# A change to a kernel

A Trainium2 kernel in raw Bass. Each change is traced through the code before it is run; then its result is given, and at the end why.

## The inputs

From the reference program:

~~~python
D_MODEL = 1024
BATCH = 1
SEQ = 256
DEPTH = 1
DEC_BATCH = 1
DEC_SEQ = 1024
PAST_LEN = 128
N_ATT_HEADS = 16
N_KV_GROUPS = 4
ATT_HEAD_DIM = D_MODEL // N_ATT_HEADS
ATT_WIDTH = N_ATT_HEADS * ATT_HEAD_DIM
KV_WIDTH = N_KV_GROUPS * ATT_HEAD_DIM
WINDOW = 128
BLOCK = 128
N_MLSTM_HEADS = 4
MLSTM_WIDTH = D_MODEL
MLSTM_HEAD_DIM = MLSTM_WIDTH // N_MLSTM_HEADS
CHUNK = 128
FORGET_BIAS = 3.0
D_FF = 2816
CONV_WIDTH = 3
EPS = 1e-6
SPLIT_SIZES = (ATT_WIDTH, KV_WIDTH, KV_WIDTH,
               MLSTM_WIDTH, MLSTM_WIDTH, MLSTM_WIDTH, MLSTM_WIDTH,
               2 * N_MLSTM_HEADS, 2 * N_MLSTM_HEADS, 2 * D_MODEL)
IN_WIDTH = int(sum(SPLIT_SIZES))
SPLIT_POINTS = tuple(int(c) for c in np.cumsum(SPLIT_SIZES)[:-1])
kernel_name = "hybrid_bidir_mlstm_swa_encoder"
F32 = jnp.float32
_drawn_inputs = setup_inputs
def setup_inputs(seed: int = 0) -> dict:
    key = jax.random.key(seed)
    ks = jax.random.split(key, 20)
    nrm = lambda k, shape, s: jax.random.normal(k, shape, F32) * s
    gain = lambda k, n: 1.0 + nrm(k, (DEPTH, n), 0.05)
    return {
        "x_prompt": nrm(ks[0], (BATCH, SEQ, D_MODEL), 1.0),
        "x_sample": nrm(ks[1], (DEC_BATCH, DEC_SEQ, D_MODEL), 1.0),
        "pre_mix_norm": gain(ks[2], D_MODEL),
        "w_in": nrm(ks[3], (DEPTH, D_MODEL, IN_WIDTH), D_MODEL ** -0.5),
        "b_in": nrm(ks[4], (DEPTH, IN_WIDTH), 0.02),
        "attn_sink": nrm(ks[5], (DEPTH, N_ATT_HEADS), 0.5),
        "mlstm_norm": gain(ks[6], MLSTM_WIDTH),
        "w_att_branch": nrm(ks[7], (DEPTH, ATT_WIDTH, D_MODEL), ATT_WIDTH ** -0.5),
        "w_mlstm_branch": nrm(ks[8], (DEPTH, MLSTM_WIDTH, D_MODEL), MLSTM_WIDTH ** -0.5),
        "w_out": nrm(ks[9], (DEPTH, D_MODEL, D_MODEL), D_MODEL ** -0.5),
        "post_mix_norm": gain(ks[10], D_MODEL),
        "pre_ffn_norm": gain(ks[11], D_MODEL),
        "w_ffn_up": nrm(ks[12], (DEPTH, D_MODEL, 2 * D_FF), D_MODEL ** -0.5),
        "ffn_conv_w": nrm(ks[13], (DEPTH, CONV_WIDTH, D_FF), CONV_WIDTH ** -0.5),
        "ffn_conv_b": nrm(ks[14], (DEPTH, D_FF), 0.02),
        "w_ffn_down": nrm(ks[15], (DEPTH, D_FF, D_MODEL), D_FF ** -0.5),
        "post_ffn_norm": gain(ks[16], D_MODEL),
    }
def setup_inputs(seed=0):
    import zlib
    import numpy as np
    out = dict(_drawn_inputs(seed))
    spreads = {}
    factors = {'attn_sink': 7.523, 'ffn_conv_b': 4.97}
    for name, (base, spread) in spreads.items():
        noise = np.random.default_rng([zlib.crc32(name.encode()), seed]).standard_normal(out[name].shape)
        drawn = base * np.exp(spread * noise) if base else spread * noise
        out[name] = __import__('jax').numpy.asarray(drawn.astype(out[name].dtype))
    for name, factor in factors.items():
        out[name] = (out[name] * factor).astype(out[name].dtype)
    return out
~~~

## The kernel

This version passes the check below. Parts that the changes do not touch are left out, as marked.

~~~python
import numpy as np
import concourse.bass as bass
from concourse import mybir
F32 = mybir.dt.float32
F32R = mybir.dt.float32r
ALU = mybir.AluOpType
ACT = mybir.ActivationFunctionType
AX = mybir.AxisListType
P = 128
D = 1024
KT = D // P
SEQ_A, SEQ_B = 256, 1024
T = SEQ_A + SEQ_B
NB = T // P
NB_A = SEQ_A // P
HEADS = 4
DH = 256
HD = 64
QPG = 4
FF = 2816
FT = FF // P
# ... lines 22 to 33 left out
U_B = 1 + HEADS * (M_UNITS + A_UNITS)
# ... lines 35 to 40 left out
FA = 16
# ... lines 42 to 44 left out
B_DOWNB = B_UPB + 2 * (FT - FA)
B_END = B_DOWNB + KT
S_AT = [3 * P * r for r in range(4)]
COLS_AT = 9
# ... lines 49 to 55 stand in the diff
def a_steps(h):
    return LAST_STEPS if h == HEADS - 1 else A_STEPS
def a_after(h):
# ... lines 59 to 69 left out
TURN_BANK = [6, 7, 5]
# ... lines 71 to 129 left out
    last = [("if", 0, 2)]
# ... lines 131 to 142 left out
    last = {}
# ... lines 144 to 148 left out
        last[bank] = (eng, count[eng])
    return out, count
GROUPS, GROUP_COUNT = group_tables()
def branch_last(p):
    return max(i for i, (u, _) in enumerate(BRANCH) if u == p % KT) + NBR * (p // KT)
def lin(f, h):
    if isinstance(h, int):
        return f(h)
    a, b = f(0), f(1)
    assert f(2) == 2 * b - a
    return h * (b - a) + a if b != a else a
def build(nc, w, xt, cols, bvo, sink, outs):
# ... lines 161 to 170 left out
    rows_d = nc.dram_tensor("rows_scratch", (4, 8, T), F32).ap()
# ... lines 172 to 174 left out
    def at(name, off, shape, dt=F32):
        return nc.alloc_sbuf_tensor_at(name, shape, dt, offset=base + off)
    unit_h = at("unit_h", 0, [P, SLOTS, KT, P], F32R)
    unit_l = at("unit_l", 20480, [P, SLOTS, KT, P], F32R)
    unit_raw = at("unit_raw", 20480, [P, SLOTS, KT, P])
    ht_h = at("ht_h", 40960, [P, KT, T], F32R)
# ... lines 181 to 212 stand in the diff
    o_ld = [at("o_ld_even", 205536, [P, 2, DH]), at("o_ld_odd", 207584, [P, 2, DH])]
    y_st = at("y_st", 209632, [P, 2, 2, P])
    small = at("small", 211680, [P, 64])
# ... lines 216 to 220 left out
    xs = at("xs", 143360, [P, KT, T])
    sq_x = at("sq_x", 81920, [P, KT, T])
# ... lines 223 to 260 left out
    ps = nc.alloc_psum_tensor("ps", [P, 8, 512], F32)
    def sem(name):
        return nc.alloc_semaphore(name)
# ... lines 264 to 281 left out
    ev_dve = sem("dense_evac_dve")
# ... lines 283 to 300 left out
    m_um = sem("m_rows_masked")
    m_x = sem("m_exp")
    m_sc = sem("m_scores_and_keys_turned")
# ... lines 304 to 310 stand in the diff
    m_c = [sem("m_state_fwd"), sem("m_state_bwd")]
    m_ol = [sem("m_o_loaded_even"), sem("m_o_loaded_odd")]
# ... lines 313 to 323 left out
    a_ql = sem("a_query_lo")
# ... lines 325 to 402 left out
    def bank_free(eng, key_of, h):
# ... lines 404 to 407 left out
        eng.wait_ge(s, lin(lambda k: GROUPS[key_of(k)][4][1], h))
# ... lines 409 to 417 left out
    def chunk_of(d, i):
        return i if d == 0 else NB - 1 - i
    def fresh(d, i):
        c = chunk_of(d, i)
        lo, hi = seq_of(c)
        return c == (lo if d == 0 else hi - 1)
    def updates(d, i):
        return i + 1 < NB and not fresh(d, i + 1)
    def updates_to(d, i):
# ... lines 427 to 432 stand in the diff
        return (6, 12)[i % 2]
    def tcol(q, d, h, c):
        return tokcol[:, q, bass.ds(h * NB + (d * HEADS * NB + c), 1)]
    ctx_block = nc.Block()
    with ctx_block as block:
        @block.sync
        def _(sp):
# ... lines 440 to 442 left out
            def load(unit_of, h):
                n1 = unit_of(1 if not isinstance(h, int) else h)
                slot = n1 % SLOTS
                if n1 >= SLOTS:
                    sp.wait_ge(d_done, lin(lambda k: GROUPS[LAST_GROUP[unit_of(k) - SLOTS]][0] + 1, h))
                sp.dma_start(unit_raw[:, slot], w[bass.ds(lin(unit_of, h), 1)]
                             .rearrange("o p (k c) -> (o p) k c", c=P)).then_inc(s_unit[slot], 16)
            def store_gate(k, h):
                for c, (a, b) in enumerate(CHUNKS):
                    pos = k * 3 + c
                    sp.wait_ge(ev_act, lin(lambda hh: GROUPS[("A", hh, pos)][3], h))
# ... lines 454 to 460 left out
            def m_loads(h, gates_h):
                for k in range(M_UNITS):
                    load(lambda hh, k=k: m_unit(hh + 1, k), h)
                    if k == 0:
                        store_gate(3, h)
# ... lines 466 to 471 stand in the diff
                for k in range(A_UNITS):
                    load(lambda hh, k=k: a_unit(hh, k), h)
# ... lines 474 to 488 left out
            sp.dma_start(bias_vo[:], bvo[0:1, :].to_broadcast([P, 2 * DH])).then_inc(s_bvo, 16)
            m_first[4]()
            m_first[5]()
            sp.wait_ge(ev_dve, GROUPS[("if", 0, 2)][3])
# ... lines 493 to 662 left out
        def _(pool):
# ... lines 664 to 675 left out
            def take(unit_of, h):
# ... lines 677 to 682 left out
                for k in range(0, KT, 2):
                    last = nc.gpsimd.tensor_tensor(unit_l[:, slot, k:k + 2], unit_raw[:, slot, k:k + 2],
# ... lines 685 to 692 left out
            def take_rest(n):
                slot = n % SLOTS
                pool.drain()
                for k in range(0, KT, 2):
                    last = nc.gpsimd.tensor_tensor(unit_l[:, slot, k:k + 2], unit_raw[:, slot, k:k + 2],
                                                   unit_h[:, slot, k:k + 2].bitcast(F32), ALU.subtract)
                last.then_inc(s_split, 1)
            def take_low(n):
                pool.wait_ge(s_wh, n)
                step = 2 if n < SLOTS else KT
                for k in range(0, KT, step):
                    last = nc.gpsimd.tensor_tensor(unit_l[:, n % SLOTS, k:k + step], unit_raw[:, n % SLOTS, k:k + step],
# ... lines 705 to 712 left out
            nc.gpsimd.tensor_tensor(unit_h[:, 0, :, low], unit_raw[:, 0, :, low], unit_h[:, 0, :, low].bitcast(F32),
                                    ALU.subtract).then_inc(s_split, 1)
            for n in range(1, 1 + M_UNITS):
                take_low(n)
            def mask_rows(i, h):
                pool.wait_ge(m_bw[i % 2], lin(lambda k: 16 * (5 * k + i // 2 + 1), h))
                nc.gpsimd.tensor_tensor(bw[:, i % 2, :, 0], bw[:, i % 2, :, 0], mask[:], ALU.add).then_inc(m_um, 1)
            def scale_queries(i, h):
                if i > 1:
                    pool.wait_ge(m_nd, lin(lambda k: NB * k + i, h))
                for d in range(2):
                    if not fresh(d, i):
                        c = chunk_of(d, i)
                        last = nc.gpsimd.tensor_tensor(qw[:, d], mq_t[:, :, c * P:(c + 1) * P],
# ... lines 727 to 761 stand in the diff
                        take(lambda k, u=A_TAKE.index(i) + 2: a_unit(k, u), h)
                if h == HEADS - 1:
                    take(lambda k: a_unit(k, A_UNITS - 1), h)
# ... lines 765 to 788 left out
            for p in range(B_UP0, B_END):
                pool.wait_ge(s_wh, high_of(p))
                slot = (U_B + p) % SLOTS
                for k in range(0, KT, 2):
                    last = nc.gpsimd.tensor_tensor(unit_l[:, slot, k:k + 2], unit_raw[:, slot, k:k + 2],
# ... lines 794 to 826 left out
        def halves_act(act):
# ... lines 828 to 906 left out
            for k in range(KT):
                act.wait_ge(s_used, used(B_DOWN0 + 3 * k + 2))
                unit_hi_b(act, B_DOWN0 + 3 * k + 4)
                dst = (cv, fs)[k % 2][:, 0:W0]
# ... lines 911 to 930 left out
            for k in range(KT):
                act.wait_ge(s_used, used(B_DOWNA + 2 * k + 1))
                dst = (cv, fs)[k % 2]
# ... lines 934 to 966 left out
        def _(act):
# ... lines 968 to 1003 left out
            def evac_m(g, h, shift=0):
                a, b = CHUNKS[g % 3]
                u = g // 3
                dst = (mq_t if u < 2 else mk_t)[:, u % 2, a:b]
# ... lines 1008 to 1066 left out
            def load_rows(i, h, shift=0):
                a, b = [(4 * d + h + shift) * NB + chunk_of(d, i) for d in range(2)]
                act.dma_start(bw[:, i % 2].rearrange("p d q t -> p d (q t)"),
                              uw_d.rearrange("(o n) q t -> o n (q t)", o=1)[:, a:b + 1:b - a]
                              .to_broadcast([P, 2, 2 * P])).then_inc(m_bw[i % 2], 16)
# ... lines 1072 to 1079 left out
            def evac_a(g, h):
                a, b = CHUNKS[g % 3]
                u = kinds(h)[g // 3]
                if u < 4:
                    if g >= 2:
                        act.wait_ge(s_gs[g % 2], lin(lambda k: 16 * (6 * k + g // 2), h))
                    evac(lambda k: ("A", k, g), h, g_st[:, g % 2, 0:b - a],
                         hc[:, HC_G + u:HC_G + u + 1]).then_inc(ev_act, 1)
                elif u < 6:
                    evac(lambda k: ("A", k, g), h, aq_t[:, u - 4, a:b], hc[:, HC_AQ + u - 4:HC_AQ + u - 3]
                         ).then_inc(ev_act, 1)
                else:
                    if g % 3 == 0:
                        act.wait_ge(m_nd, lin(lambda k: NB * (k + 1), h))
                    for r in range(2):
                        evac(lambda k: ("A", k, g), h, kk_t[r * HD:(r + 1) * HD, a:b],
                             hc[0:HD, HC_AKV:HC_AKV + 1], rows=slice(0, HD))
                    evac(lambda k: ("A", k, g), h, av_t[HD:P, a:b], hc[HD:P, HC_AKV:HC_AKV + 1],
                         rows=slice(HD, P)).then_inc(ev_act, 1)
# ... lines 1099 to 1105 left out
                     ).then_inc(ev_act, 1)
            def exponents(i, h):
                act.wait_ge(m_um, lin(lambda k: NB * k + i + 1, h))
# ... lines 1109 to 1117 stand in the diff
                nc.scalar.activation(mk_t.rearrange("p e (c t) -> p c e t", t=P)[:, i:NB - i:NB - 1 - 2 * i],
                                     ps[:, 7, :].rearrange("p (c e t) -> p c e t", c=2, e=2),
                                     ACT.Copy).then_inc(m_ev, 1)
# ... lines 1121 to 1146 stand in the diff
                        load_o(i + 2, h)
                for g in a_after(h):
                    evac_a(g, h)
                if dense:
# ... lines 1151 to 1157 left out
            def load_o(i, h):
                if i > 6:
                    act.wait_ge(m_ss, lin(lambda k: 5 * k + i - 6, h))
                for s in range(2):
                    act.wait_ge(s_os[s], lin(lambda k: 16 * 5 * (k + 1), h))
                for d in range(2):
                    act.dma_start(o_ld[i % 2][:, d, :], zo[bass.ds(h, 1), chunk_of(d, i)]
                                  .rearrange("o p t -> (o p) t")).then_inc(m_ol[i % 2], 16)
            def rstd(i, h):
                act.wait_ge(m_ss, lin(lambda k: 5 * k + i - 4, h))
                nc.scalar.activation(small[:, 8:10], small[:, gsum(i):gsum(i) + 2], ACT.Ln, bias=eps_col, scale=0.25 / DH)
                act.drain()
                nc.scalar.activation(small[:, 10:12], small[:, 8:10], ACT.Exp, scale=-0.5)
                act.drain()
                for d in range(2):
                    c = chunk_of(d, i)
                    last = nc.scalar.activation(h_acc[:, c], h_acc[:, c], ACT.Copy, scale=small[:, 10 + d:11 + d])
                last.then_inc(m_yn, 1)
            def finish_y(i, h):
                act.wait_ge(m_y, lin(lambda k: 5 * k + i - 4, h))
                if i > 5:
                    act.wait_ge(s_ym, lin(lambda k: 32 * (5 * k + i - 5), h))
                for dt in range(2):
                    last = nc.scalar.activation(y_st[:, dt], ps[:, 7, 256 * dt:256 * dt + 256]
                                                .rearrange("p (c t) -> p c t", c=2), ACT.Copy,
                                                scale=hc[:, HC_MLN + dt:HC_MLN + dt + 1])
                last.then_inc(m_ye, 1)
                act.wait_ge(m_ye, lin(lambda k: 5 * k + i - 4, h))
                for d in range(2):
                    c = chunk_of(d, i)
                    act.dma_start(ym_d.rearrange("(h e p) t -> h p e t", e=2, p=P)
                                  [bass.ds(h, 1), :, :, c * P:(c + 1) * P].rearrange("o p e t -> (o p) e t"),
                                  y_st[:, :, d, :]).then_inc(s_ym, 16)
# ... lines 1191 to 1312 left out
        def _(dve):
# ... lines 1314 to 1332 left out
            def if_sum(c):
                a, b = CHUNKS[c]
                rows = slice(0, 4 * HEADS)
                dve.wait_ge(s_ifl, c + 1)
                V.scalar_tensor_tensor(r_if[rows, a:b], ps[rows, GROUPS[("if", 0, c)][1], 0:b - a],
                                       colt[rows, C_IF:C_IF + 1], r_if[rows, a:b], ALU.add, ALU.add).then_inc(ev_dve, 1)
            def evac_vo(blk, h, shift=0):
                dve.wait_ge(d_done, lin(lambda k: GROUPS[("M", k + shift, 12 + blk)][0] + 1, h))
                if blk == 0:
                    dve.wait_ge(s_bvo, lin(lambda k: 16 * (k + shift + 1), h))
                if blk >= 2:
# ... lines 1344 to 1349 stand in the diff
                                ALU.add).then_inc(ev_dve, 1)
            for c, (a, b) in enumerate(CHUNKS):
# ... lines 1352 to 1354 left out
                if c == 1:
                    dve.wait_ge(s_cstp, 1)
                    V.scalar_tensor_tensor(absrel[:], absrel[:], -1.0, absrel[:], ALU.mult, ALU.max)
# ... lines 1358 to 1360 left out
                    V.tensor_tensor(absrel[:], absrel[:], y_st.rearrange("p a b t -> p (a b t)")[:, 0:3 * P], ALU.max)
                dve.wait_ge(s_rs, c + 1)
                for k in range(KT + 1):
                    if k < KT:
                        V.scalar_tensor_tensor(xs[:, k, a:b], xs[:, k, a:b], colt[:, C_PRE + k:C_PRE + k + 1],
                                               ps[:, 2 + c, 0:b - a], ALU.mult, ALU.mult).then_inc(s_xn, 1)
                    if k:
                        dve.wait_ge(s_xh, c * KT + k)
# ... lines 1369 to 1375 stand in the diff
            V.memset(r_mp[0:36], 0.0)
            dve.drain()
# ... lines 1378 to 1385 left out
            V.scalar_tensor_tensor(r_b[0:36], r_f[0:36], -1.0, r_f[0:36], ALU.mult, ALU.max).then_inc(p_abs, 1)
# ... lines 1387 to 1415 left out
            V.tensor_tensor(r_b[0:36].rearrange("p (c t) -> p c t", t=P),
                            r_li[0:36].rearrange("p (c t) -> p c t", t=P),
                            ulast[0:36].unsqueeze(2).to_broadcast([36, NB, P]), ALU.add)
            V.tensor_scalar(r_m[0:36], r_m[0:36], -1.0, None, ALU.mult).then_inc(p_args, 1)
            for blk in range(3, NB):
                if blk == COLS_AT:
                    dve.wait_ge(p_col, 1)
                    V.tensor_copy(tokcol[:], ps[:, 2, 0:320].rearrange("p (q r) -> p q r", q=4)).then_inc(p_tc, 1)
                evac_vo(blk, 0)
            def weights(i, h):
                if i < NB // 2:
# ... lines 1427 to 1433 stand in the diff
                dve.wait_ge(m_cu[d], lin(lambda k: 8 * k + updates_to(d, i), h))
                if i == 0 and h:
                    dve.wait_ge(s_ya, 16 * NB * h)
                src = ps[:, 5:7, 0:DH + 1]
                if fresh(d, i):
                    last = V.tensor_copy(c_st[:, d], src)
                else:
                    last = V.scalar_tensor_tensor(
                        c_st[:, d], c_st[:, d], decay[:, bass.ds(h * NB + (d * HEADS * NB + chunk_of(d, i)), 1)], src,
                        ALU.mult, ALU.add)
                last.then_inc(m_c[d], 1)
            def normalise_h(i, h):
# ... lines 1446 to 1453 left out
                for d in range(2):
# ... lines 1455 to 1457 left out
                    else:
                        last = V.scalar_tensor_tensor(h_acc[:, ch[d]], ps[:, 3 + d, 0:DH], small[:, 2 + d:3 + d],
                                                      h_acc[:, ch[d]], ALU.mult, ALU.add)
                last.then_inc(m_h, 1)
            def gated(i, h):
# ... lines 1463 to 1469 left out
                for d in range(2):
                    last = V.scalar_tensor_tensor(o[:, d], h_acc[:, ch[d]], 1.0, h_acc[:, ch[d]],
                                                  ALU.mult, ALU.mult, accum_out=small[:, gsum(i) + d:gsum(i) + d + 1])
                last.then_inc(m_ss, 1)
            def mlstm(h, dense):
                dve.drain()
                V.tensor_copy(hc[:, 0:2 * NB:2], tokcol[:, 2, bass.ds(h * NB, NB)])
                V.tensor_copy(hc[:, 1:2 * NB:2][:, ::-1], tokcol[:, 2, bass.ds(h * NB + HEADS * NB, NB)])
                V.tensor_copy(hc[:, HC_AQ:HC_AQ + 2], colt[:, bass.ds(h * 2 + C_AQ, 2)])
                V.tensor_copy(hc[:, HC_AKV:HC_AKV + 1], colt[:, bass.ds(h + C_AKV, 1)])
                V.tensor_copy(hc[:, HC_G:HC_G + 4], colt[:, bass.ds(h * 4 + C_G, 4)])
# ... lines 1481 to 1492 stand in the diff
            def scores_max(j, h):
                kb = kblocks(j)
# ... lines 1495 to 1499 left out
                for r in range(QPG):
                    V.scalar_tensor_tensor(prob[:, r, a:b], absrel[:, a:b], slope8[:, bass.ds(h * QPG + r, 1)],
# ... lines 1502 to 1822 left out
        def _(pe):
            mm = nc.tensor.matmul
            def in_unit(n):
                return (lambda k: unit_h[:, n % SLOTS, k]), (lambda k: unit_l[:, n % SLOTS, k])
            def dense(out_ap, unit, rhs, kts=KT, k_first=0, first=True, last=True, before=None):
                hi, lo = rhs
                for k in range(kts):
# ... lines 1830 to 1834 left out
                    ins = mm(out_ap, wl, hi(k + k_first), start=False, stop=last and k == kts - 1)
# ... lines 1836 to 1854 left out
            def vo_group(blk, h, shift=0):
# ... lines 1856 to 1859 left out
                if blk == 0 and h + shift == 0:
# ... lines 1861 to 1865 left out
                    for k in range(KT):
                        ins = mm(ps[:, bank, :], ht_h[:, k, t], unit_l[:, 0:4, k], start=False, stop=k == KT - 1)
# ... lines 1868 to 1871 left out
                for k in range(KT):
                    mm(ps[:, bank, :], ht_h[:, k, t], unit_h[:, 0:4, k], start=k == 0, stop=False)
                    mm(ps[:, bank, :], ht_h[:, k, t], unit_l[:, 0:4, k], start=False, stop=False)
                    ins = mm(ps[:, bank, :], ht_l[:, k, t], unit_h[:, 0:4, k], start=False, stop=k == KT - 1)
# ... lines 1876 to 1881 left out
            def if_group(c):
# ... lines 1883 to 1892 left out
                for k in range(KT):
                    ht_tile(k)
                    mm(out, unit_h[:, 0, k], ht_h[:, k, a:b], start=k == 0, stop=False)
                    ins = mm(out, unit_h[:, 0, k], ht_l[:, k, a:b], start=False, stop=k == KT - 1)
                    if k == KT - 1:
                        ins.then_inc(d_done, 1)
                    for g in BESIDE_IF[c]:
# ... lines 1900 to 1903 left out
                        ins = mm(beside, wl(k), ht_h[:, k, a:b], start=False, stop=k == KT - 1)
                        if k == KT - 1:
                            ins.then_inc(d_done, 1)
# ... lines 1907 to 1916 left out
            for g in range(12, 22):
                if g == 12 + COLS_AT:
                    pe.wait_ge(p_exp, 1)
                    pe.wait_ge(s_cstp, 1)
                    for q in range(4):
                        ins = nc.tensor.transpose(ps[:, 2, 80 * q:80 * q + 80], r80[0:80, q], ident[0:80, 0:80])
                    ins.then_inc(p_col, 1)
                m_dense(g, 0)
            pe.wait_ge(p_tc, 1)
            def m_scores(i, h):
                if i == 0:
                    pe.wait_ge(ev_act, lin(lambda k: GROUPS[("M", k, 11)][3], h))
                else:
                    pe.wait_ge(m_ev, lin(lambda k: NB // 2 * k + i, h))
                for n, c in enumerate((i, NB - 1 - i)):
                    t = slice(c * P, (c + 1) * P)
                    for dt in range(2):
                        nc.tensor.transpose(ps[:, 7, 256 * n + P * dt:256 * n + P * dt + P], mk_t[:, dt, t], ident[:])
                    for dt in range(2):
                        ins = mm(ps[:, 2, P * n:P * n + P], mk_t[:, dt, t], mq_t[:, dt, t], start=dt == 0, stop=dt == 1)
                ins.then_inc(m_sc, 1)
            def m_numden(i, h):
                if i == 0:
                    pe.wait_ge(ev_dve, lin(lambda k: GROUPS[("M", k, 21)][3], h))
# ... lines 1941 to 1949 stand in the diff
                    if not fresh(d, i):
                        pe.wait_ge(m_c[d], lin(lambda k: 8 * k + updates_to(d, i - 1), h))
                        for dt in range(2):
                            ins = mm(ps[:, 3 + d, 0:DH + 1], qw[:, d, dt], c_st[:, d, dt], start=False, stop=dt == 1)
                ins.then_inc(m_nd, 1)
# ... lines 1955 to 1961 stand in the diff
                if before:
# ... lines 1963 to 1971 stand in the diff
                if i > 5:
                    pe.wait_ge(m_ye, lin(lambda k: 5 * k + i - 5, h))
                for d in range(2):
                    for dt in range(2):
                        ins = nc.tensor.transpose(ps[:, 7, 256 * dt + P * d:256 * dt + P * d + P],
                                                  h_acc[:, chunk_of(d, i), dt * P:(dt + 1) * P], ident[:])
                ins.then_inc(m_y, 1)
            def turn_values(h):
                for c in range(NB):
                    bank, at_c = (5, c) if c < 6 else (6, c - 6)
                    ins = nc.tensor.transpose(ps[:, bank, at_c * HD:(at_c + 1) * HD],
                                              av_t[HD:P, c * P:(c + 1) * P], ident[HD:P, HD:P])
                ins.then_inc(a_avt, 1)
            def mlstm(h, is_dense):
                m_scores(0, h)
                for g in range(2):
                    unit_group("A", 0, g, h)
                for i in range(NB):
                    m_numden(i, h)
                    m_update(0, i, h)
# ... lines 1992 to 2003 stand in the diff
                    unit_group("A", g // 3, g % 3, h)
                def before_values(k):
                    if k == KT - 1:
                        for d in range(2):
                            pe.wait_ge(m_c[d], lin(lambda k: 8 * (k + 1), h))
                        pe.wait_ge(ev_act, GROUPS[("A", h, a_after(h)[-1])][3])
                if is_dense:
                    unit_group("M", 0, 0, h, 1, before=before_values)
# ... lines 2012 to 2017 left out
            def a_scores(j, h):
# ... lines 2019 to 2024 left out
                pe.wait_ge(a_ql, lin(lambda k: NB * k + j + 1, h))
                for r in range(QPG):
                    lo = S_AT[r] + a
                    while lo < S_AT[r] + b:
                        hi = min(S_AT[r] + b, (lo // 512 + 1) * 512)
                        k0 = (j - 1) * P + lo - S_AT[r]
                        for n, keys in enumerate((kk_h, kk_l)):
                            ins = mm(ps[:, 2 + lo // 512, lo % 512:lo % 512 + hi - lo], q_st[j > 0][:, r % 2, r // 2],
                                     keys[:, k0:k0 + hi - lo], start=n == 0, stop=n == 1)
                        lo = hi
                ins.then_inc(a_s_done, 1)
            def a_turn(j, h):
# ... lines 2037 to 2040 left out
                for n, blk in enumerate(kb):
# ... lines 2042 to 2046 left out
                    for r in range(QPG):
                        ins = nc.tensor.transpose(ps[:, TURN_BANK[n], r * P:(r + 1) * P], prob[:, r, o:o + P], ident[:])
# ... lines 2049 to 2051 left out
            def a_values(j, h):
# ... lines 2053 to 2056 left out
                for n, blk in enumerate(kb):
                    vals = v_block(blk).rearrange("p s e -> p (s e)")
                    mm(ps[:, 5, :], vals, prob_h[:, n], start=n == 0, stop=False)
                    ins = mm(ps[:, 5, :], vals, prob_l[:, n], start=False, stop=n == len(kb) - 1)
# ... lines 2061 to 2125 left out
            def chunks_of(bank0, p, hi, lo, chunks, **kw):
                for c, (a, b) in enumerate(chunks):
                    ins = dense(ps[:, bank0 + c, 0:b - a], in_unit(U_B + p), (lambda k: hi(k)[:, a:b], lambda k: lo(k)[:, a:b]),
                                **kw)
                return ins
            def feature_sum(st, m, bank):
                pe.wait_ge(q_acc[st], all_added(st, m))
                for c, (a, b) in enumerate(WCH[1] if st and m < 2 else WCH[0]):
                    ins = mm(ps[:, bank + c, 0:b - a], ones[:], acc[st][:, a:b], start=True, stop=True)
# ... lines 2135 to 2242 left out
            for c, (a, b) in enumerate(LAST_CH):
                for k in range(4, KT):
# ... lines 2245 to 2252 left out
                    ins = dense(ps[:, bank, 0:b - a], in_unit(U_B + B_DOWNB + k), f_rows(a, b), kts=FT - FA, k_first=FA)
# ... lines 2254 to 2343 left out
~~~

## The check

Each version is built for the chip and then run in the instruction-level simulator with its race detector on. The run must end, and the outputs must be finite and agree with the reference within bounds. A version can fail by a data race, a semaphore race, a deadlock, NaN or inf, wrong values, a read of memory that it has not written, or a refusal by the build. The simulator fills memory that was never written with NaN and refuses most reads of bytes that still belong to an earlier tile.

## Change 1, to the kernel above

~~~diff
--- before.py
+++ after.py
@@ -49,7 +49,7 @@
 FIRST_STORES = 6
 A_TAKE = [0, 1, 3, 4, 6]
 LAST_TAKE = [1, 3, 5, 7, NB]
-A_STEPS = [[2], [3, 4], [5, 6], [7], [8, 9], [10, 11], [12, 13], [14, 15], [16, 17], [18]]
+A_STEPS = [[2], [3, 4], [5, 6], [7], [8, 9], [10, 11], [12, 13], [14], [15, 16], [17, 18]]
 LAST_STEPS = [[g] for g in range(2, 12)]
 def kinds(h):
     return [2, 3, 4, 5, 6, 0, 1] if h == HEADS - 1 else list(range(7))
@@ -181,32 +181,38 @@
     ht_l = at("ht_l", 81920, [P, KT, T], F32R)
     mq_t = at("mq_t", 122880, [P, 2, T])
     mk_t = at("mk_t", 133120, [P, 2, T])
-    v_tok = at("v_tok", 143360, [P, NB, DH + 1])
-    h_acc = at("h_acc", 153664, [P, NB, DH])
-    c_st = at("c_st", 163904, [P, 2, 2, DH + 1])
-    prob = at("prob", 153664, [P, QPG, 3 * P])
-    prob_h = at("prob_h", 159808, [P, 3, QPG * P], F32R)
+    v_tok = at("v_tok", 143360, [P, NB, DH + 2])
+    v_hi = at("v_hi", 143360, [P, NB, DH + 2], F32R)
+    v_lo = at("v_lo", 168064, [P, NB, DH], F32R)
+    h_acc = at("h_acc", 153696, [P, NB, DH])
+    c_st = at("c_st", 163936, [P, 2, 2, DH + 1])
+    prob = at("prob", 153696, [P, QPG, 3 * P])
+    prob_h = at("prob_h", 159840, [P, 3, QPG * P], F32R)
     prob_l = at("prob_l", 199392, [P, 3, QPG * P], F32R)
-    ya_st = at("ya_st", 165952, [HD, QPG, P])
-    aq_t = at("aq_t", 168032, [P, 2, T])
-    kk_t = at("kk_t", 178272, [P, T])
-    av_t = at("av_t", 183392, [P, T])
-    s_sv = at("s_sv", 178272, [P, NB // 2, 2, P])
-    bw = at("bw", 183392, [P, 2, 2, 2, P])
-    ident = at("ident", 188512, [P, P])
-    mask = at("mask", 189024, [P, 2, P])
-    absrel = at("absrel", 190048, [P, 3 * P])
-    tokcol = at("tokcol", 191584, [P, 4, 2 * HEADS * NB])
-    decay = at("decay", 193376, [P, 2 * HEADS * NB])
+    ya_st = at("ya_st", 165984, [HD, QPG, P])
+    aq_t = at("aq_t", 168064, [P, 2, T])
+    kk_t = at("kk_t", 178304, [P, T])
+    av_t = at("av_t", 183424, [P, T])
+    s_sv = at("s_sv", 178304, [P, NB // 2, 2, P])
+    bw = at("bw", 183424, [P, 2, 2, 2, P])
+    ex_l = at("ex_l", 183424, [P, 2, 2, 2, P], F32R)
+    ident = at("ident", 188544, [P, P])
+    mask = at("mask", 189056, [P, 2, P])
+    absrel = at("absrel", 190080, [P, 3 * P])
+    tokcol = at("tokcol", 191616, [P, 4, 2 * HEADS * NB])
+    decay = at("decay", 193408, [P, 2 * HEADS * NB])
     slope8 = at("slope8", 193792, [P, 16])
     sinks = at("sinks", 193856, [P, 16])
     bias_vo = at("bias_vo", 194240, [P, 2 * DH])
-    ex = [at("ex_0", 196288, [P, 2, P]), at("ex_1", 187488, [P, 2, P])]
+    ex = [at("ex_0", 196288, [P, 2, P]), at("ex_1", 187520, [P, 2, P])]
     qw = at("qw", 197312, [P, 2, 2, P])
     wk = at("wk", 199392, [P, 2, DH])
+    ex_h = [at("ex_h0", 196288, [P, 2, P], F32R), at("ex_h1", 187520, [P, 2, P], F32R)]
+    wk_l = at("wk_l", 199392, [P, 2, DH], F32R)
+    wk_h = at("wk_h", 194240, [P, 2, DH], F32R)
     v_hl = [at("v_hl_a", 196288, [P, 6, 2, HD], F32R), at("v_hl_b", 207584, [P, NB - 6, 2, HD], F32R)]
-    kk_h = at("kk_h", 183392, [P, T], F32R)
-    kk_l = at("kk_l", 178272, [P, T], F32R)
+    kk_h = at("kk_h", 183424, [P, T], F32R)
+    kk_l = at("kk_l", 178304, [P, T], F32R)
     q_st = [at("q_st_first", 205536, [P, 2, 2, P], F32R), at("q_st", 209632, [P, 2, 2, P], F32R)]
     g_st = at("g_st", 201440, [P, 2, 512])
     o_st = at("o_st", 205536, [P, 2, DH])
@@ -304,7 +310,14 @@
     m_ev = sem("m_scores_and_keys_kept")
     m_a = sem("m_weights")
     m_q = sem("m_query_scaled")
-    m_wk = sem("m_wk")
+    m_va = sem("m_values_rounded")
+    m_vl = sem("m_values_lo")
+    m_v = sem("m_values_hi")
+    m_am = sem("m_weights_whole")
+    m_eh = sem("m_weights_hi")
+    m_ks = [sem("m_keys_scaled_fwd"), sem("m_keys_scaled_bwd")]
+    m_kh = [sem("m_keys_scaled_hi_fwd"), sem("m_keys_scaled_hi_bwd")]
+    m_wk = [sem("m_wk_fwd"), sem("m_wk_bwd")]
     m_nd = sem("m_numden")
     m_h = sem("m_numden_read")
     m_cu = [sem("m_update_fwd"), sem("m_update_bwd")]
@@ -427,6 +440,12 @@
         return sum(updates(d, n) for n in range(i + 1))
     def side(d, i):
         return int(chunk_of(d, i) >= NB // 2)
+    def pair(i):
+        return slice(i, NB - i, NB - 1 - 2 * i)
+    def low_place(c):
+        return 9 - 2 * c if c < NB // 2 else 8 - 2 * (NB - 1 - c)
+    def low_pair(i):
+        return v_lo[:, 8 - 2 * i:10 - 2 * i][:, ::-1]
     def o_loads(i, h):
         return (3 * h + (i - 5) // 2 + 1) if i % 2 else (2 * h + (i - 6) // 2 + 1)
     def gsum(i):
@@ -466,6 +485,8 @@
                     if k == 3:
                         if gates_h is not None:
                             sp.wait_ge(ev_dve, GROUPS[("M", gates_h, 21)][3])
+                        for d in range(2):
+                            sp.wait_ge(m_cu[d], 8 * (h + 1))
                         sp.dma_start(bias_vo[:], bvo[bass.ds(h + 1, 1), :].to_broadcast([P, 2 * DH])
                                      ).then_inc(s_bvo, 16)
             def a_loads(h):
@@ -727,35 +748,50 @@
                                                        bw[:, i % 2, d, 1].unsqueeze(1).to_broadcast([P, 2, P]),
                                                        ALU.mult)
                 last.then_inc(m_q, 1)
-            def scale_keys(i, h):
+            def scale_keys(d, i, h, done):
+                if not updates(d, i):
+                    return
                 if i < NB // 2:
-                    pool.wait_ge(m_ev, lin(lambda k: NB // 2 * k + i + 1, h))
-                for d in range(2):
-                    if i and updates_to(d, i - 1):
-                        pool.wait_ge(m_cu[d], lin(lambda k: 8 * k + updates_to(d, i - 1), h))
-                for d in range(2):
-                    if updates(d, i):
-                        c = chunk_of(d, i)
-                        last = nc.gpsimd.tensor_tensor(wk[:, d].rearrange("p (e t) -> p e t", e=2),
-                                                       mk_t[:, :, c * P:(c + 1) * P],
-                                                       tcol(3, d, h, c).unsqueeze(2).to_broadcast([P, 2, P]),
-                                                       ALU.mult)
-                last.then_inc(m_wk, 1)
+                    pool.wait_ge(m_ev, NB // 2 * h + i + 1)
+                if i and updates_to(d, i - 1):
+                    pool.wait_ge(m_cu[d], 8 * h + updates_to(d, i - 1))
+                c = chunk_of(d, i)
+                nc.gpsimd.tensor_tensor(wk[:, d].rearrange("p (e t) -> p e t", e=2), mk_t[:, :, c * P:(c + 1) * P],
+                                        tcol(3, d, h, c).unsqueeze(2).to_broadcast([P, 2, P]), ALU.mult
+                                        ).then_inc(done[d], 1)
+            def keys_low(d, i, h):
+                if not updates(d, i):
+                    return
+                pool.wait_ge(m_kh[d], 8 * h + updates_to(d, i))
+                nc.gpsimd.tensor_tensor(wk_l[:, d], wk[:, d], wk_h[:, d].bitcast(F32), ALU.subtract
+                                        ).then_inc(m_wk[d], 1)
             def mlstm(h):
                 take(lambda k: a_unit(k, 0), h)
                 for i in range(2):
                     mask_rows(i, h)
                 pool.wait_ge(m_sel, lin(lambda k: k + 1, h))
-                scale_keys(0, h)
+                whole = h == HEADS - 1
+                for d in range(2):
+                    scale_keys(d, 0, h, m_wk if whole else m_ks)
+                for d in range(2):
+                    if not whole:
+                        keys_low(d, 0, h)
                 take(lambda k: a_unit(k, 1), h)
                 for i in range(NB - 1):
                     scale_queries(i + 1, h)
                     if h == HEADS - 1 and i in LAST_TAKE:
                         take_high(a_unit(h, LAST_TAKE.index(i) + 2))
-                    if i + 1 < NB - 1:
-                        scale_keys(i + 1, h)
+                    if whole:
+                        for d in range(2):
+                            scale_keys(d, i + 1, h, m_wk)
+                    else:
+                        scale_keys(0, i + 1, h, m_ks)
                     if i + 2 < NB:
                         mask_rows(i + 2, h)
+                    if not whole:
+                        keys_low(0, i + 1, h)
+                        scale_keys(1, i + 1, h, m_ks)
+                        keys_low(1, i + 1, h)
                     if h == HEADS - 1 and i in LAST_TAKE:
                         take_rest(a_unit(h, LAST_TAKE.index(i) + 2))
                     if h < HEADS - 1 and i in A_TAKE:
@@ -1109,9 +1145,25 @@
                 if i >= 2:
                     act.wait_ge(m_nd, lin(lambda k: NB * k + i - 1, h))
                 for d in range(2):
-                    last = nc.scalar.activation(ex[i % 2][:, side(d, i)], bw[:, i % 2, d, 0], ACT.Exp,
-                                                bias=tcol(0, d, h, chunk_of(d, i)))
+                    dst = ex[i % 2][:, side(d, i)] if h == HEADS - 1 else bw[:, i % 2, d, 0]
+                    last = nc.scalar.activation(dst, bw[:, i % 2, d, 0], ACT.Exp, bias=tcol(0, d, h, chunk_of(d, i)))
                 last.then_inc(m_x, 1)
+            def weights_high(i, h):
+                act.wait_ge(m_am, NB * h + i + 1)
+                nc.scalar.activation(ex_h[i % 2][:], bw[:, i % 2, :, 0], ACT.Identity).then_inc(m_eh, 1)
+            def keys_high(d, i, h):
+                if updates(d, i):
+                    act.wait_ge(m_ks[d], 8 * h + updates_to(d, i))
+                    nc.scalar.activation(wk_h[:, d], wk[:, d], ACT.Identity).then_inc(m_kh[d], 1)
+            def round_values(i, h):
+                if i == 0:
+                    act.wait_ge(ev_dve, GROUPS[("M", h, 21)][3])
+                    if h:
+                        act.wait_ge(a_ql, NB * h)
+                nc.scalar.activation(low_pair(i), v_tok[:, pair(i), 0:DH], ACT.Identity).then_inc(m_va, 1)
+            def values_high(i, h):
+                act.wait_ge(m_vl, NB // 2 * h + i + 1)
+                nc.scalar.activation(v_hi[:, pair(i)], v_tok[:, pair(i)], ACT.Identity).then_inc(m_v, 1)
             def keep_scores(i, h):
                 act.wait_ge(m_sc, lin(lambda k: NB // 2 * k + i + 1, h))
                 nc.scalar.activation(s_sv[:, i], ps[:, 2, 0:2 * P].rearrange("p (c t) -> p c t", c=2), ACT.Copy)
@@ -1121,26 +1173,56 @@
             def mlstm(h, dense):
                 act.wait_ge(m_sel, lin(lambda k: k + 1, h))
                 exponents(0, h)
+                if dense:
+                    round_values(0, h)
                 keep_scores(0, h)
+                if dense:
+                    for d in range(2):
+                        keys_high(d, 0, h)
+                    weights_high(0, h)
                 evac_a(0, h)
+                if dense:
+                    values_high(0, h)
                 exponents(1, h)
                 evac_a(1, h)
-                for i in range(NB):
+                for i in range(NB if dense else 0):
+                    if 1 <= i < NB - 1:
+                        exponents(i + 1, h)
+                    if i + 1 < NB // 2:
+                        round_values(i + 1, h)
+                    if i == 3:
+                        nc.scalar.preload_act_table_set("natural_log_exp_and_others")
+                    if i > 5:
+                        finish_y(i - 1, h)
+                    if i + 1 < NB // 2:
+                        keep_scores(i + 1, h)
+                    keys_high(0, i + 1, h)
+                    if i + 1 < NB:
+                        weights_high(i + 1, h)
+                    evac_a(a_steps(h)[i][0], h)
+                    if i + 2 < NB:
+                        load_rows(i + 2, h)
+                    if i + 1 < NB // 2:
+                        values_high(i + 1, h)
+                    keys_high(1, i + 1, h)
+                    for g in a_steps(h)[i][1:]:
+                        evac_a(g, h)
+                    if i >= 5:
+                        rstd(i, h)
+                    if 3 <= i < NB - 2:
+                        load_o(i + 2, h)
+                for i in range(0 if dense else NB):
                     if 1 <= i < NB - 1:
                         exponents(i + 1, h)
                     if i == 3:
                         nc.scalar.preload_act_table_set("natural_log_exp_and_others")
                     if i > 5:
                         finish_y(i - 1, h)
-                    if i + 1 < NB // 2 and len(a_steps(h)[i]) < 2:
+                    if i + 1 < NB // 2:
                         keep_scores(i + 1, h)
                     evac_a(a_steps(h)[i][0], h)
                     if i + 2 < NB:
                         load_rows(i + 2, h)
-                    if i + 1 < NB // 2 and len(a_steps(h)[i]) == 2:
-                        keep_scores(i + 1, h)
-                    for g in a_steps(h)[i][1:]:
-                        evac_a(g, h)
                     if i >= 5:
                         rstd(i, h)
                     if 3 <= i < NB - 2:
@@ -1344,6 +1426,8 @@
                     dve.wait_ge(s_os[blk % 2], lin(lambda k: 16 * (5 * (k + shift) + blk // 2), h))
                 elif shift:
                     dve.wait_ge(s_os[blk % 2], lin(lambda k: 16 * 5 * (k + shift), h))
+                if blk == 0 and shift:
+                    V.memset(v_tok[:, :, DH:DH + 2], 1.0)
                 bank = GROUPS[("M", h + shift, 12 + blk)][1]
                 V.tensor_tensor(v_tok[:, blk, 0:DH], ps[:, bank, 0:DH], bias_vo[:, 0:DH], ALU.add)
                 V.tensor_tensor(o_st[:, blk % 2], ps[:, bank, DH:2 * DH], bias_vo[:, DH:2 * DH],
@@ -1369,7 +1453,7 @@
                         V.tensor_tensor(ht_l[:, k - 1, a:b], xs[:, k - 1, a:b], ht_h[:, k - 1, a:b].bitcast(F32),
                                         ALU.subtract).then_inc(s_htd, 1)
             dve.drain()
-            V.memset(v_tok[:, :, DH:DH + 1], 1.0)
+            V.memset(v_tok[:, :, DH:DH + 2], 1.0)
             V.memset(r_li[0:36], 0.0)
             V.memset(r_f[0:36], 0.0)
             V.memset(r_m[0:36], 0.0)
@@ -1427,7 +1511,20 @@
                     dve.wait_ge(m_ev, lin(lambda k: NB // 2 * k + i + 1, h))
                 dve.wait_ge(m_x, lin(lambda k: NB * k + i + 1, h))
                 kept = s_sv[:, min(i, NB - 1 - i)]
-                V.tensor_tensor(ex[i % 2][:], ex[i % 2][:], kept, ALU.mult).then_inc(m_a, 1)
+                if h == HEADS - 1:
+                    V.tensor_tensor(ex[i % 2][:], ex[i % 2][:], kept, ALU.mult).then_inc(m_a, 1)
+                    return
+                if i >= NB // 2:
+                    kept = kept[:, ::-1]
+                V.tensor_tensor(bw[:, i % 2, :, 0], bw[:, i % 2, :, 0], kept, ALU.mult).then_inc(m_am, 1)
+            def weights_low(i, h):
+                dve.wait_ge(m_eh, NB * h + i + 1)
+                V.tensor_tensor(ex_l[:, i % 2, :, 0], bw[:, i % 2, :, 0], ex_h[i % 2][:].bitcast(F32), ALU.subtract
+                                ).then_inc(m_a, 1)
+            def values_low(i, h):
+                dve.wait_ge(m_va, NB // 2 * h + i + 1)
+                V.tensor_tensor(low_pair(i), v_tok[:, pair(i), 0:DH], low_pair(i).bitcast(F32), ALU.subtract
+                                ).then_inc(m_vl, 1)
             def state(d, i, h):
                 if not updates(d, i):
                     return
@@ -1481,12 +1578,20 @@
                 V.tensor_copy(hc[:, HC_MLN:HC_MLN + 2], colt[:, bass.ds(h * 2 + C_MLN, 2)]).then_inc(m_sel, 1)
                 if dense:
                     next_columns(h + 1)
+                if dense:
+                    values_low(0, h)
                 weights(0, h)
+                if dense:
+                    weights_low(0, h)
                 for i in range(NB):
                     normalise_h(i, h)
                     state(0, i, h)
                     if i + 1 < NB:
                         weights(i + 1, h)
+                    if dense and i + 1 < NB // 2:
+                        values_low(i + 1, h)
+                    if dense and i + 1 < NB:
+                        weights_low(i + 1, h)
                     if i >= 5:
                         gated(i, h)
                     state(1, i, h)
@@ -1941,9 +2046,18 @@
                 else:
                     pe.wait_ge(m_h, lin(lambda k: NB * k + i, h))
                 pe.wait_ge(m_a, lin(lambda k: NB * k + i + 1, h))
-                for d in range(2):
-                    ins = mm(ps[:, 3 + d, 0:DH + 1], ex[i % 2][:, side(d, i)], v_tok[:, chunk_of(d, i)],
-                             start=True, stop=fresh(d, i))
+                if h == HEADS - 1:
+                    for d in range(2):
+                        ins = mm(ps[:, 3 + d, 0:DH + 1], ex[i % 2][:, side(d, i)], v_tok[:, chunk_of(d, i), 0:DH + 1],
+                                 start=True, stop=fresh(d, i))
+                else:
+                    pe.wait_ge(m_v, NB // 2 * h + min(i, NB // 2 - 1) + 1)
+                    for d in range(2):
+                        c = chunk_of(d, i)
+                        mm(ps[:, 3 + d, 0:DH + 2], ex_h[i % 2][:, d], v_hi[:, c], start=True, stop=False)
+                        mm(ps[:, 3 + d, 0:DH + 2], ex_l[:, i % 2, d, 0], v_hi[:, c], start=False, stop=False)
+                        ins = mm(ps[:, 3 + d, 0:DH], ex_h[i % 2][:, d], v_lo[:, low_place(c)], start=False,
+                                 stop=fresh(d, i))
                 if i:
                     pe.wait_ge(m_q, lin(lambda k: 9 * k + i, h))
                 for d in range(2):
@@ -1955,7 +2069,7 @@
             def m_update(d, i, h):
                 if not updates(d, i):
                     return
-                pe.wait_ge(m_wk, lin(lambda k: 9 * k + i + 1, h))
+                pe.wait_ge(m_wk[d], 8 * h + updates_to(d, i))
                 if i == 0 and d == 0 and h:
                     pe.wait_ge(a_o, NB * h)
                 before = updates_to(1 - d, i - 1 if d == 0 else i)
@@ -1963,9 +2077,15 @@
                     pe.wait_ge(m_c[1 - d], lin(lambda k: 8 * k + before, h))
                 if updates_to(d, i) > 1:
                     pe.wait_ge(m_c[d], lin(lambda k: 8 * k + updates_to(d, i) - 1, h))
+                c = chunk_of(d, i)
                 for dt in range(2):
-                    ins = mm(ps[:, 5 + dt, 0:DH + 1], wk[:, d, dt * P:(dt + 1) * P], v_tok[:, chunk_of(d, i)],
-                             start=True, stop=True)
+                    half = slice(dt * P, (dt + 1) * P)
+                    if h == HEADS - 1:
+                        ins = mm(ps[:, 5 + dt, 0:DH + 1], wk[:, d, half], v_tok[:, c, 0:DH + 1], start=True, stop=True)
+                        continue
+                    mm(ps[:, 5 + dt, 0:DH + 2], wk_h[:, d, half], v_hi[:, c], start=True, stop=False)
+                    mm(ps[:, 5 + dt, 0:DH + 2], wk_l[:, d, half], v_hi[:, c], start=False, stop=False)
+                    ins = mm(ps[:, 5 + dt, 0:DH], wk_h[:, d, half], v_lo[:, low_place(c)], start=False, stop=True)
                 ins.then_inc(m_cu[d], 1)
             def m_turn(i, h):
                 pe.wait_ge(m_yn, lin(lambda k: 5 * k + i - 4, h))
@@ -1992,12 +2112,10 @@
                     if i > 5:
                         m_turn(i - 1, h)
                     steps = a_steps(h)[i]
-                    if i + 1 < NB // 2 and len(steps) < 2:
+                    if i + 1 < NB // 2:
                         m_scores(i + 1, h)
                     unit_group("A", steps[0] // 3, steps[0] % 3, h)
                     m_update(1, i, h)
-                    if i + 1 < NB // 2 and len(steps) == 2:
-                        m_scores(i + 1, h)
                     for g in steps[1:]:
                         unit_group("A", g // 3, g % 3, h)
                 for g in a_after(h):
~~~

### Trace

1. Inventory, in diff order.
 - `A_STEPS` moves groups 15 and 17 one step later.
 - SBUF: `v_tok` widens to 258 columns. `v_hi`, `v_lo`, `ex_l`, `ex_h`, `wk_l` and `wk_h` are new overlays, and many offsets rise by 32.
 - Semaphores: `m_va`, `m_vl`, `m_v`, `m_am`, `m_eh`, `m_ks`, `m_kh` are new, and `m_wk` is split per direction.
 - Helpers `pair`, `low_place` and `low_pair` are new.
 - SP adds `m_cu` waits before the `bias_vo` load.
 - GpSimd splits `scale_keys` and adds `keys_low`.
 - ScalarE: exponents go into `bw` in place, four rounding helpers are added, and there are now two loops.
 - VectorE adds the low parts and a second ones column.
 - PE uses three F32R products for heads 0 to 2; `m_scores` is now always before `m_update(1, i)`.

2. Space. `v_tok` is 10·258·4 = 10320, ending at 153680, below 153696. `h_acc` ends at 163936. `c_st` (4112) ends at 168048. `aq_t` and `v_lo` both span 168064 to 178304. `kk_t` ends at 183424. `bw` (4096) ends at 187520 and `ex_1` at 188544, where `ident` begins. `mask` starts at 189056, `absrel` at 190080, `tokcol` from 191616 to 192896, `decay` from 193408 to 193728, below 193792. `ya_st` ends at 168032. The printed buffers fit. The 512 bytes between `tokcol` and `decay` may belong to a tensor in the lines left out; nothing printed settles that.

3. Does `v_lo` survive the `aq_t` evacuations? Places are 1024 bytes each. `low_place` gives chunks 0..4 places 9,7,5,3,1 and chunks 5..9 places 0,2,4,6,8. The last reads are: places 0,1 at i=5; 2,3 at i=6; 4,5 at i=7; 6,7 at i=8; 8,9 at `m_numden(9)`. Groups 12..14 fill places 0..4 and 15..17 places 5..9. At i=6, group 13 follows `m_update(1, 6)`. At i=7, group 14 follows `m_update(0, 7)`, the last reader of place 4. At i=8, group 15 is first and group 16 follows `m_update(1, 8)`. Group 17 follows `m_numden(9)`. TensorE matmuls complete in program order according to the Trainium skill's TensorE page, so each evacuation's group wait covers earlier reads.

4. The edge is group 16. With `CHUNKS` widths 256, 512, 512 it writes places 6 and 7, both finished. With 512 first it would reach place 8, still needed at i=9. The table is in the lines left out. The moved schedule fits the 256-first table exactly: groups 13 and 16 fall after the second update and group 17 at i=9, so the printed lines show no conflict.

5. Who writes `v_lo` first, and after what? `round_values(0)` waits on `ev_dve` for group 21 and, for h>0, `a_ql` at `NB * h`, so the previous head's queries are read. `low_pair(0)` is places 9,8 and `pair(0)` chunks 0,9; `low_pair(4)` is 1,0 with chunks 4,5. Both match `low_place`. `values_low` waits `m_va`, `values_high` waits `m_vl`, and PE waits `m_v` at `5h + min(i, 4) + 1`. `v_hi` is rewritten through its F32R name with both ones columns, set by the widened memset.

6. `bw`. `exponents(i)` writes `bw[:, i % 2, d, 0]` after `m_um`. `weights` multiplies and raises `m_am`, `weights_high` rounds and raises `m_eh`, and `weights_low` writes `ex_l` and raises `m_a`. For i≥5, direction 0 is the high chunk, and `kept[:, ::-1]` puts that score first, so index d is right.

7. Can `load_rows(i + 2)` overwrite `ex_l` while PE reads it? It is issued after `evac_a(a_steps(h)[i][0], h)`, whose group follows `m_numden(i)` on PE. That matmul waited for `m_a` and `m_q`, so VectorE, ScalarE and GpSimd readers of the slot are also finished. Closed. `ex_h[(i+1)%2]` is rewritten after `exponents(i + 1)` waited for `m_nd` at i, so `m_numden(i-1)` is over.

8. Keys. `updates(0, 1)` and `updates(1, 7)` are false, giving 8 per direction and head. `scale_keys` waits the prior `m_cu[d]` and raises `m_ks[d]`; `keys_high` raises `m_kh[d]`; `keys_low` overwrites `wk` in place and raises `m_wk[d]`. `m_update` waits `8h + updates_to(d, i)`. Head 3 raises `m_wk` directly from 24 on, so the counts agree. At i=9 the helpers return at `updates`.

9. `wk_h` covers `bias_vo`, 194240 to 196288. The first `keys_high` follows `round_values(0)`'s wait for the last biased evacuation. The next bias load waits for both `m_cu` at 8(h+1). Could that hold SP too early? It sits after the load of M unit 3. If SLOTS is 5, as the 20480-byte spacing suggests, that load already waits for A unit 5, whose last group 17 is at i=9 and follows all updates.

10. Deadlock, start of a head. ScalarE: exponents, rounding, `keep_scores(0)` gives `m_ev`. GpSimd: both `scale_keys` before either `keys_low`. ScalarE: both `keys_high`, then `weights_high(0)`, fed by VectorE's `values_low(0)` and `weights(0)`. `values_high(0)` and `weights_low(0)` follow, and `m_numden(0)` opens.

11. Deadlock, middle trip i=3. ScalarE: `keys_high(0, 4)` needs GpSimd after `m_update(0, 3)`, which PE issues before the A group. `weights_high(4)` needs `weights(4)`, after `state(0, 3)`. `load_rows(5)` precedes `keys_high(1, 4)`, while GpSimd runs `mask_rows(5)` and `keys_low(0, 4)` before `scale_keys(1, 4)`; both supplies were already issued. At i=8 and 9, `rstd` and `finish_y` depend on VectorE work after `weights_low(9)`, already fed, and the group 18 evacuation's `m_nd` wait follows `m_numden(9)`. No cycle.

12. PSUM. The products write 258 columns of one bank with `start=True` first, and the lo product covers 256. Column 256 is opened by the first product and accumulated by the second; on hardware its flags never need the `stop`, since the Trainium skill's PSUM page says `last_mm` has no observable effect there. F32R operands are written through F32R names by ScalarE, VectorE or GpSimd; none of the GpSimd operands is in PSUM. Three-term splitting keeps accuracy.

13. Weighing. The riskiest access is `aq_t` overwriting `v_lo`, closed by the position of groups 12 to 17 relative to the last `m_update` or `m_numden` that reads their places, given the 256-first chunks. What remains open is the hidden chunk table and unseen neighbours of the shifted buffers. No printed line leads to a failure, so the forecast is a pass.

Verdict before the run: it passes the check (chance of passing: 70 in 100).

### Result

The version passed the check. It also gave the right result on a Trainium2 chip.

## Why change 1 passed

A near version read memory that it had not written, or went out of bounds:

~~~text
RuntimeError: Attempt to read data for sbuf tensor v_hi_57 (id: 14) accessed memory that's potentially conflicting with
  - v_tok_56 (line 176, 
~~~

From that version to this one:

~~~diff
--- before.py
+++ after.py
@@ -1164,5 +1164,5 @@
             def values_high(i, h):
                 act.wait_ge(m_vl, NB // 2 * h + i + 1)
-                nc.scalar.activation(v_hi[:, pair(i), 0:DH], v_tok[:, pair(i), 0:DH], ACT.Identity).then_inc(m_v, 1)
+                nc.scalar.activation(v_hi[:, pair(i)], v_tok[:, pair(i)], ACT.Identity).then_inc(m_v, 1)
             def keep_scores(i, h):
                 act.wait_ge(m_sc, lin(lambda k: NB // 2 * k + i + 1, h))
@@ -1427,4 +1427,6 @@
                 elif shift:
                     dve.wait_ge(s_os[blk % 2], lin(lambda k: 16 * 5 * (k + shift), h))
+                if blk == 0 and shift:
+                    V.memset(v_tok[:, :, DH:DH + 2], 1.0)
                 bank = GROUPS[("M", h + shift, 12 + blk)][1]
                 V.tensor_tensor(v_tok[:, blk, 0:DH], ps[:, bank, 0:DH], bias_vo[:, 0:DH], ALU.add)
~~~

The near version broke at the ownership of the two ones columns of `v_tok`. `v_hi` lies on the same bytes, and PE reads `v_hi[:, c]` over all 258 columns in both `ex_h`/`ex_l` and `wk_h`/`wk_l` products. `nc.scalar.activation(v_hi[:, pair(i)], v_tok[:, pair(i)], ACT.Identity)` rewrites all 258 columns under the `v_hi` name before `m_v` lets PE read.

The near version rounded only `0:DH`. Columns 256 and 257 then still belonged to `v_tok`, written by the memset, and the message refuses a read of `v_hi` as conflicting with `v_tok`. That the reader was a PE product is likely; the message does not name it.

Once those columns pass to `v_hi`, the next head's read through `v_tok` needs them written under `v_tok` again. `if blk == 0 and shift:` with `V.memset(v_tok[:, :, DH:DH + 2], 1.0)` does that, including for head 3, which reads `v_tok[:, c, 0:DH + 1]`. The full-width activation without this memset is not run.

The rule, from the message and the stated check, is that most reads of bytes under a name other than the one that last wrote them are refused. The other risk, `aq_t` over `v_lo`, is held by group order, given a 256-column first chunk.

The trace in hindsight. The forecast was right. Step 13 rested it on `aq_t` over `v_lo`; step 5 is the one that bears on the near version's fault. It named the full-width rewrite through `v_hi` and the widened memset, though it did not follow the columns into the next head, where the `shift` memset returns them to `v_tok`. Step 4 inferred the 256-first chunk table from lines left out; the clean run agrees with it. Step 9 guessed SLOTS as 5 from spacing; 20480 bytes over 4096 per slot gives 5, but the constant is unprinted. Step 2 left the 512 bytes from 192896 to 193408 open; the run shows no conflict there. Step 12 stated "Three-term splitting keeps accuracy" without a test against the code; the check and the chip result support it. Step 11 is wrong on one point: at i=8, `finish_y(7)` comes before `weights_high(9)` on ScalarE, so it cannot depend on VectorE work after `weights_low(9)`. It depends on `gated(7)`, which VectorE issues one trip earlier, through `rstd(7)` and `m_turn(7)`. The conclusion of no cycle stands.

To carry over. When a second tensor name is laid over a buffer and readers take the full row, check that every column, constant ones included, is written under the reading name before each read, and rewritten under the old name before the next head reads through that.
